# A change to a kernel

A Trainium2 kernel in raw Bass. Each change is traced through the code before it is run; then its result is given, and at the end why.

## The inputs

From the reference program:

~~~python
D_MODEL = 1024
BATCH = 1
SEQ = 256
DEPTH = 1
D_MIX = D_MODEL
D_CONV = D_MIX // 2
D_RET = D_MIX - D_CONV
N_RET_HEADS = 4
RET_HEAD_DIM = D_RET // N_RET_HEADS
CONV_WIDTH = 31
CHUNK = 128
D_FF = ((8 * D_MODEL // 3 + 255) // 256) * 256
D_PLE = 256
ROPE_BASE = 10000.0
EPS = 1e-6
D_IN = 2 * D_CONV + 4 * D_RET
DEPTH_2 = 2
GRID_W = 64
CTX_LEN = 256
N_MIXERS = 2
HEAD_DIM = 64
DA_HEADS = D_MODEL // (2 * HEAD_DIM)
NA_HEADS = D_MODEL // HEAD_DIM
NA_WIN_ROWS = 8
NA_WIN_COLS = 16
D_FF_2 = ((8 * D_MODEL + 3 * 256 - 1) // (3 * 256)) * 256
ROPE_THETA = 10000.0
Q_BLOCK = 128
_drawn_inputs = setup_inputs
def setup_inputs(seed=0):
    out = dict(first_inputs(seed))
    for name, value in second_inputs(seed + 1).items():
        if name != "x":
            out[name + "_2"] = value
    return out
def setup_inputs(seed=0):
    import zlib
    import numpy as np
    out = dict(_drawn_inputs(seed))
    spreads = {}
    factors = {'mix_pre_norm': 4.377,
     'conv_dw_b': 4.599,
     'conv_ln_w': 8.0,
     'conv_ln_b': 8.0,
     'mix_post_norm': 7.416,
     'ffn_pre_norm': 7.502,
     'ffn_post_norm': 8.0,
     'ple_post_norm': 8.0,
     'ada_b_2': 4.408,
     'norm_mix_2': 8.0,
     'norm_ffn_2': 5.067,
     'da_lambda_q1_2': 7.526,
     'da_lambda_k1_2': 8.0,
     'da_subln_2': 8.0,
     'na_rpb_2': 200.0,
     'norm_final_2': 23.274}
    for name, (base, spread) in spreads.items():
        noise = np.random.default_rng([zlib.crc32(name.encode()), seed]).standard_normal(out[name].shape)
        drawn = base * np.exp(spread * noise) if base else spread * noise
        out[name] = __import__('jax').numpy.asarray(drawn.astype(out[name].dtype))
    for name, factor in factors.items():
        out[name] = (out[name] * factor).astype(out[name].dtype)
    return out
~~~

## The kernel

This version passes the check below. Parts that the changes do not touch are left out, as marked.

~~~python
from contextlib import ExitStack
import numpy as np
import concourse.bass as bass
from concourse import mybir
F32 = mybir.dt.float32
F32R = mybir.dt.float32r
BF16 = mybir.dt.bfloat16
ALU = mybir.AluOpType
ACT = mybir.ActivationFunctionType
AX_X = mybir.AxisListType.X
P = 128
D = 1024
KT = D // P
SEQ = 256
NT = 2 * SEQ
FF = 2816
FT = FF // P
EPS = 1e-6
HALF = 4
SLOTS = 4
CONV_W = 31
CONV_T = 4
RET_H = 4
DA_H = 8
NA_H = 16
LAM_INIT = 0.2
NEG = -1.0e37
PHASES = [("in_u", 4), ("in_f", 6), ("in_v", 2), ("out", 4), ("gu", 22), ("dn", 12), ("pp", 1), ("pg", 4)]
for _l in range(2):
    PHASES += [(f"q{_l}", 4), (f"k{_l}", 4), (f"v{_l}", 4), (f"wo{_l}", 4), (f"gu{_l}", 22), (f"dn{_l}", 12)]
class Phase:
    def __init__(self, name, step0, steps, pair0):
        self.name, self.step0, self.steps, self.pair0 = name, step0, steps, pair0
        self.per_pair = 3 if name.startswith("dn") else 1
        self.body = 1 if name == "pp" else 2 * self.per_pair
        self.iters = steps // self.body
        self.pairs = 4 if name == "pp" else steps // self.per_pair
def plan():
    out, step, pair = {}, 0, 0
    for name, steps in PHASES:
        out[name] = ph = Phase(name, step, steps, pair)
        step += steps
        pair += ph.pairs
    return out, step
PH, STEPS = plan()
UNITS = 2 * STEPS
XL_COUNT = {"m0": 6 * KT, "f0": 8 * KT, "m1": 10 * KT, "f1": 11 * KT}
SUMMED = {"post1": "out", "fpost1": "dn", "ple1": "pg", "f0": "wo0", "m1": "dn0", "f1": "wo1", "final": "dn1"}
NORMS = ["pre1", "post1", "fpre1", "fpost1", "c0", "ple1", "m0", "f0", "m1", "f1", "final"]
PCOLS = [("mix_pre", KT), ("mix_post", KT), ("ffn_pre", KT), ("ffn_post", KT), ("ple_post", KT), ("final", KT),
         ("n_mix", 2 * KT), ("n_ffn", 2 * KT), ("ada_b", 96), ("conv_w", CONV_T * CONV_W), ("conv_b", CONV_T),
         ("ln_w", CONV_T), ("ln_b", CONV_T), ("subln", 1), ("lam", 256)]
PAT = {}
_at = 0
for _n, _w in PCOLS:
    PAT[_n] = (_at, _w)
    _at += _w
NPAR = _at
ADA_UNITS = 6 * D // P
ADA_SLOTS = 4
ADA_WOVEN = {"in_u": (3, 3, 0, 6)}
_at = 6
for _n, _per, _slots in (("out", 1, 2), ("gu", 1, 2), ("dn", 4, 4), ("pg", 2, 4), ("q0", 4, 4), ("k0", 3, 3), ("v0", 3, 3)):
    ADA_WOVEN[_n] = (_per, _slots, _at, _per * PH[_n].pairs)
    _at += _per * PH[_n].pairs
assert _at == 2 * ADA_UNITS and ADA_WOVEN["pg"][2] >= ADA_UNITS
def last_tenant(name, s):
    last = None
    for other, (_, slots, a0, units) in ADA_WOVEN.items():
        if other == name:
            return last
        if s < slots:
            last = max(a for a in range(a0, a0 + units) if (a - a0) % slots == s)
def slot_tenants(name, s):
    n = 0
    for other, (_, slots, _, units) in ADA_WOVEN.items():
        if other == name:
            return n
        n += units // slots if s < slots else 0
def build(nc, wall, wada, cond, xin, pin, par, tab, tab_ret, tab_rope, tab_mask, rpb, out):
    with ExitStack() as ctx:
        sems = {}
        def S(name):
            if name not in sems:
                sems[name] = ctx.enter_context(nc.semaphore(name))
            return sems[name]
        base = nc.sbuf_base
        base = (base + 31) // 32 * 32
        limit = nc.sbuf_usable_end
        arena_bytes = (limit - base) // 32 * 32
        ctx.enter_context(nc.sbuf_tensor("arena", [P, arena_bytes // 4], F32))
        cursor = [base]
        def at(name, shape, offset, dt=F32):
            size = 4 * int(np.prod(shape[1:]))
            assert offset + size <= base + arena_bytes, (name, offset + size - base - arena_bytes)
            return nc.alloc_sbuf_tensor_at(name, shape, dt, offset=offset)
        def sb(name, shape, dt=F32):
            o = cursor[0]
            cursor[0] = (o + 4 * int(np.prod(shape[1:])) + 31) // 32 * 32
            return at(name, shape, o, dt)
        class Region:
            def __init__(self, offset, size):
                self.o, self.end = offset, offset + size
            def take(self, name, shape, dt=F32):
                o = self.o
                self.o = (o + 4 * int(np.prod(shape[1:])) + 31) // 32 * 32
                assert self.o <= self.end, (name, self.o - self.end)
                return at(name, shape, o, dt)
        h = sb("h", [P, KT, NT])
        xs_at = cursor[0]
        xh = sb("xh", [P, KT, NT], F32R)
        xl = sb("xl", [P, KT, NT], F32R)
        y = sb("y", [P, KT, NT])
        y_at = cursor[0] - 4 * KT * NT
        raw = sb("raw", [P, SLOTS, HALF, 256])
        wh = sb("wh", [P, SLOTS, HALF, 256], F32R)
        wl = sb("wl", [P, SLOTS, HALF, 256], F32R)
        rstd = sb("rstd", [P, NT])
        prm = sb("prm", [P, NPAR])
        ones = sb("ones", [P, P])
        ident = sb("ident", [P, P])
        mod = sb("mod", [P, 2, 48, 2])
        gsc = sb("gsc", [P, 2, 2, KT, 2])
        lam4 = sb("lam4", [P, 8])
        eps = sb("eps", [P, 1])
        idle = sb("idle", [P, 1])
        big_at = cursor[0]
        BIG = 4 * FT * NT * 2
        assert big_at + BIG <= base + arena_bytes, big_at + BIG - base - arena_bytes
        sq = at("sq", [P, KT, NT], xs_at)
        fh = {SEQ: at("fh1", [P, FT, SEQ], big_at, F32R), NT: at("fh2", [P, FT, NT], big_at, F32R)}
        fl = {SEQ: at("fl1", [P, FT, SEQ], big_at + 4 * FT * SEQ, F32R),
              NT: at("fl2", [P, FT, NT], big_at + 4 * FT * NT, F32R)}
        sil = at("sil", [P, 2, NT], y_at)
        ft = at("ft", [P, 2, NT], y_at + 8 * NT)
        r = Region(big_at, BIG)
        u = r.take("u", [P, 16, SEQ])
        vb = r.take("vb", [P, 2, 512])
        up = r.take("up", [P, CONV_T, CONV_W - 1 + SEQ])
        cy = r.take("cy", [P, CONV_T, SEQ])
        sw = r.take("sw", [P, 8, SEQ])
        st = r.take("st", [P, RET_H, 384])
        on = r.take("on", [P, 2, RET_H, P])
        dt_ = r.take("dt_", [P, RET_H, 384])
        rcs = r.take("rcs", [P, 2, SEQ])
        ssq = r.take("ssq", [P, 8])
        csb = at("csb", [P, 2, D], big_at + BIG - 4 * D * (ADA_SLOTS + 2))
        ada = at("ada", [P, ADA_SLOTS, D], big_at + BIG - 4 * D * ADA_SLOTS)
        unread = nc.alloc_sbuf_tensor_at("unread", [P, D], BF16, offset=big_at + BIG - 4 * D * (ADA_SLOTS + 2) - 2 * D)
        assert r.o <= big_at + BIG - 4 * D * (ADA_SLOTS + 2) - 2 * D
        mix = at("mix", [P, KT, SEQ], y_at)
        r = Region(big_at, BIG)
        ptf = r.take("ptf", [P, 2, SEQ])
        pth = r.take("pth", [P, 2, SEQ], F32R)
        ptl = r.take("ptl", [P, 2, SEQ], F32R)
        ppo = r.take("ppo", [P, KT, SEQ])
        r = Region(big_at, BIG)
        qk = r.take("qk", [P, 2, KT, NT])
        vv = r.take("vv", [P, 4, D])
        rope = r.take("rope", [P, 2, SEQ])
        qkr = r.take("qkr", [P, 2, 2, NT])
        rtmp = r.take("rtmp", [P, 2, 2, SEQ])
        e2 = r.take("e2", [P, 2, 2, 512])
        pt = r.take("pt", [P, 2, 4, P])
        sm = r.take("sm", [P, 6, 16])
        osq = r.take("osq", [P, 2, P])
        ort = r.take("ort", [P, 4, DA_H])
        sww = at("sww", [P, 2, KT, SEQ], y_at)
        r = Region(big_at, BIG)
        q1 = r.take("q1", [P, KT, SEQ])
        k1 = r.take("k1", [P, KT, NT])
        v1 = r.take("v1", [P, 4, D])
        bias = r.take("bias", [P, 2, NA_H, SEQ])
        e1 = r.take("e1", [P, 2, 512])
        pt1 = r.take("pt1", [P, 2, 4, P])
        sm1 = r.take("sm1", [P, 8, 8])
        qks = r.take("qks", [P, 2, SEQ + NT])
        o1 = at("o1", [P, 2, D], y_at)
        mask = at("mask", [P, SEQ], y_at + 12 * D)
        ps = ctx.enter_context(nc.psum_tensor("ps", [P, 8, 512], F32))
        landed = [S(f"landed{k}") for k in range(SLOTS)]
        hi_ready, lo_ready = S("hi_ready"), S("lo_ready")
        units_done = S("units_done")
        ada_landed = [S(f"ada_landed{k}") for k in range(ADA_SLOTS)]
        ada_used = S("ada_used")
        bank_free = S("bank_free")
        def pair_banks(j, n, wide=False):
            if n == SEQ and wide:
                return ps[:, 2 * j:2 * j + 2, 0:SEQ]
            if n == SEQ:
                return ps[:, j, :].rearrange("p (a b) -> p a b", a=2)
            return ps[:, 2 * j:2 * j + 2, :]
        def tile_bank(j, o, n, wide=False):
            return ps[:, j, o * SEQ:o * SEQ + SEQ] if n == SEQ and not wide else ps[:, 2 * j + o, 0:n]
        csb_ps = (ps[:, 2:4, :], ps[:, 5:7, :])
        conv_ps = ps[:, 6:8, :].rearrange("p a (b c) -> p (a b) c", b=2)
        def par_ap(name, a=0, n=None):
            o, w = PAT[name]
            n = w - a if n is None else n
            return prm[:, o + a:o + a + n]
        def run(eng, ph, body, peel=0):
            if ph.iters - peel > 1:
                with eng.Fori(0, ph.iters - peel) as i:
                    body(i)
            elif ph.iters - peel == 1:
                body(0)
            for i in range(ph.iters - peel, ph.iters):
                body(i)
        def pair_done(eng, ph, i, pair):
            eng.wait_ge(units_done, i * (2 * ph.body) + (2 * ph.step0 + 2 * ph.per_pair * (pair + 1) + SLOTS))
        def steps(eng, iters, per, depth, step):
            for w in range(per):
                step(0, w)
            with eng.Fori(1, iters) as i:
                for w in range(per):
                    step(i, w)
            for w in range(depth):
                step(iters, w)
        def live(i, w, iters, per):
            return not isinstance(i, int) or 0 <= i * per + w < iters * per
        def square_sums(name, n):
            if n == SEQ:
                return sq[:, 0:2, SEQ:NT], sq[:, 2, SEQ:NT]
            home = sq if name == "m1" else y
            return home[:, 0:2, :], home[:, 2, :]
        def settled(eng):
            eng.wait_ge(S("x_in"), 16)
        class Link:
            def __init__(self, eng, name):
                self.eng, self.sem, self.n, self.off = eng, S(name), 0, 0
            def __call__(self, ins):
                self.n += 1
                ins.then_inc(self.sem, 1)
                self.eng.wait_ge(self.sem, self.off + self.n)
            def steps(self, iters, per, depth, links, step):
                def counted(i, w):
                    if not isinstance(i, int):
                        if w == 0:
                            self.n0, self.n = self.n, 0
                        self.off = i * links + (self.n0 - links)
                    step(i, w)
                    if not isinstance(i, int) and w == per - 1:
                        assert self.n == links, (self.n, links)
                        self.n, self.off = self.n0 + links * (iters - 1), 0
                steps(self.eng, iters, per, depth, counted)
        block = ctx.enter_context(nc.Block())
        @block.sync
        def _(sp):
            def load(u_, slot):
                sp.wait_ge(lo_ready, u_ + 1)
                sp.dma_start(raw[:, slot, :, :], wall[u_, :, :, :]).then_inc(landed[slot], 16)
            def load_ada(name, i, s):
                per, slots, a0, _ = ADA_WOVEN[name]
                n = 2 * per
                if s < slots and last_tenant(name, s) is not None:
                    sp.wait_ge(ada_used, last_tenant(name, s) + 1 + ADA_SLOTS)
                sp.wait_ge(ada_used, i * n + (a0 + s + 1 + ADA_SLOTS - slots))
                sp.dma_start(ada[:, s % slots, :], wada[i * n + (a0 + s), :, :]).then_inc(ada_landed[s % slots], 16)
            def stream(u0, u1, name=None):
                n = SLOTS if name is None else 4 * PH[name].per_pair
                a = 0 if name is None else 2 * ADA_WOVEN[name][0]
                if u1 - u0 >= n:
                    with sp.Fori(0, (u1 - u0) // n) as i:
                        for s in range(n):
                            load(i * n + (u0 + s), (u0 + s) % SLOTS)
                            for s_ in range(s * a // n, (s + 1) * a // n):
                                load_ada(name, i, s_)
                for u_ in range(u0 + (u1 - u0) // n * n, u1):
                    load(u_, u_ % SLOTS)
            sp.dma_start(h[:, :, 0:SEQ], xin[:, :, 0:SEQ]).then_inc(S("x_in"), 16)
            sp.dma_start(csb[:], bass.AP(cond.tensor, 0, [[0, P], [D, 2], [1, D]])).then_inc(S("cond_in"), 16)
            for s in range(2):
                load(s, s)
            sp.dma_start(prm[:], par).then_inc(S("prm_in"), 16)
            sp.dma_start(ident[:], tab).then_inc(S("tab_in"), 16)
            sp.dma_start(dt_[:], tab_ret[:, 0:RET_H * 384].rearrange("p (a b) -> p a b", a=RET_H))\
                .then_inc(S("ret_in"), 16)
            sp.dma_start(rcs[:], tab_ret[:, RET_H * 384:].rearrange("p (a b) -> p a b", a=2))\
                .then_inc(S("ret_in"), 16)
            for u_ in range(2, 2 * PH["in_u"].steps):
                load(u_, u_ % SLOTS)
                if u_ >= 2:
                    load_ada("in_u", 0, u_ - 2)
            sp.dma_start(h[:, :, SEQ:NT], xin[:, :, SEQ:NT]).then_inc(S("ctx_in"), 16)
            at_ = 2 * PH["in_u"].steps
            for name in list(ADA_WOVEN)[1:]:
                if at_ < 2 * PH[name].step0:
# ... lines 288 to 291 left out
            for k in range(0, KT, 4):
                sp.wait_ge(S("final_ready"), k + 4)
                sp.dma_start(out[:, k:k + 4, :], y[:, k:k + 4, 0:SEQ]).then_inc(S("stored"), 16)
            sp.wait_ge(S("stored"), 32)
        @block.gpsimd
        def _(pool):
            def low(u_, slot):
                pool.wait_ge(hi_ready, u_ + 1)
                nc.gpsimd.tensor_tensor(wl[:, slot, :, :], raw[:, slot, :, :], wh[:, slot, :, :].bitcast(F32),
                                        ALU.subtract).then_inc(lo_ready, 1)
# ... lines 302 to 304 left out
            def lows(u0, u1):
                with pool.Fori(0, (u1 - u0) // SLOTS) as i:
                    for s in range(SLOTS):
                        low(i * SLOTS + (u0 + s), (u0 + s) % SLOTS)
                for u_ in range(u0 + (u1 - u0) // SLOTS * SLOTS, u1):
                    low(u_, u_ % SLOTS)
# ... lines 311 to 325 left out
            pool.wait_ge(S("swap_in"), 8 * 16)
            pool.wait_ge(bank_free, PH["v0"].pair0 + 2)
            with pool.Fori(0, DA_H // 2) as i:
                for hh in range(2):
# ... lines 330 to 349 left out
        def _(act):
            def high(u_, n, slot):
                act.wait_ge(landed[slot], n * 16)
                act.wait_ge(units_done, u_ + 1)
                nc.scalar.activation(wh[:, slot, :, :], raw[:, slot, :, :], ACT.Copy).then_inc(hi_ready, 1)
            def high_step(ph, i, j):
                for half in range(2):
                    c = 2 * (ph.step0 + j + 1) + half
                    if isinstance(i, int) and c + 2 * ph.body * i >= UNITS:
                        return
                    high(i * (2 * ph.body) + c, i * (2 * ph.body // SLOTS) + (c // SLOTS + 1), c % SLOTS)
            def stream_only(ph, peel=0):
                def body(i):
                    for j in range(ph.body):
                        high_step(ph, i, j)
                run(act, ph, body, peel)
            preloads = [0]
            def preload(func):
                if preloads[0]:
                    act.wait_ge(S("preloaded"), preloads[0])
                nc.scalar.activation(idle[:], eps[:], func).then_inc(S("preloaded"), 1)
                preloads[0] += 1
            def root(name, n, t0=0):
                preload(ACT.Sqrt)
                act.wait_ge(S("sum_ready"), NORMS.index(name) + 1)
                nc.scalar.activation(rstd[:, t0:n], ps[:, 4, t0:n], ACT.Sqrt, scale=1.0 / D, bias=eps[:, 0:1])\
                    .then_inc(S("root_ready"), 1)
            def norm(name, src, n, h_count=None, t0=0):
                for k in range(KT):
                    if h_count is not None:
                        act.wait_ge(S("h_ready"), h_count + k + 1)
                    nc.scalar.activation(sq[:, k, t0:n], src[:, k, t0:n], ACT.Square).then_inc(S("sq_ready"), 1)
                root(name, n, t0)
            def split(sem, count0, src, n, scale=None):
                for k in range(KT):
                    act.wait_ge(S(sem), count0 + k + 1)
                    nc.scalar.activation(xh[:, k, 0:n], src[:, k, 0:n], ACT.Copy,
                                         scale=1.0 if scale is None else scale[:, k:k + 1]).then_inc(S("xh_ready"), 1)
            def split_shifted(count0, l, shift, n):
                for k in range(KT):
                    act.wait_ge(S("xr_ready"), count0 + k + 1)
                    for c in range(n // SEQ):
                        t = slice(c * SEQ, c * SEQ + SEQ)
                        nc.scalar.activation(xh[:, k, t], y[:, k, t], ACT.Identity,
                                             bias=mod[:, l, 8 * shift + k, c:c + 1]).then_inc(S("xh_ready"), 1)
# ... lines 395 to 399 left out
            act.wait_ge(S("cond_in"), 16)
            nc.scalar.activation(csb[:], csb[:], ACT.Silu).then_inc(S("cond_ready"), 1)
            act.wait_ge(S("consts"), 2)
            root("pre1", SEQ)
# ... lines 404 to 406 left out
            def take(ph, i, j, dst, src, func):
                pair_done(act, ph, i, j)
                act.wait_ge(bank_free, i * 2 + (ph.pair0 + j + 2))
                settled(act)
                nc.scalar.activation(dst, src, func).then_inc(bank_free, 1)
# ... lines 412 to 418 left out
            def take_qkg(i):
                gate = isinstance(i, int)
                if gate:
                    act.wait_ge(bank_free, PH["in_f"].pair0 + 4 + 2)
                    for half in range(2):
                        a, b = slice(64 * half, 64 * half + 64), slice(64 - 64 * half, 128 - 64 * half)
                        act.dma_start(sw[a, :, :], u[b, 4:12, :]).then_inc(S("ret_swap"), 16)
                for j in range(2):
                    high_step(PH["in_f"], i, j)
                    take(PH["in_f"], i, j, u[:, bass.ds(i * 4 + (2 * j + 4), 2), :], pair_banks(j, SEQ),
                         ACT.Silu if gate else ACT.Copy)
# ... lines 430 to 449 left out
            for c in range(CONV_T):
                nc.scalar.activation(mix[:, c, :], cy[:, c, :], ACT.Silu, scale=par_ap("ln_w", c, 1),
                                     bias=par_ap("ln_b", c, 1)).then_inc(S("mix_conv"), 1)
                act.wait_ge(S("mix_conv"), c + 1)
                nc.scalar.activation(xh[:, c, 0:SEQ], mix[:, c, :], ACT.Copy).then_inc(S("xh_ready"), 1)
            act.wait_ge(S("mix_ret"), 1)
            for c in range(CONV_T, KT):
                nc.scalar.activation(xh[:, c, 0:SEQ], mix[:, c, :], ACT.Copy).then_inc(S("xh_ready"), 1)
            act.wait_ge(S("cond_ready"), 1)
            act.wait_ge(S("ret_on"), 1)
            act.wait_ge(S("ln_root"), 1)
            for c in range(2):
                nc.scalar.activation(csb_ps[c], csb[:, c, :].rearrange("p (a b) -> p a b", a=2), ACT.Copy)\
                    .then_inc(S("cond_psum"), 1)
            stream_only(PH["out"])
            root("post1", SEQ)
            norm("fpre1", h, SEQ, 0)
            split("xr_ready", KT, y, SEQ, par_ap("ffn_pre"))
            def gate_up(ph, n, f0):
                def body(i):
                    for j in range(2):
                        high_step(ph, i, j)
                        pair_done(act, ph, i, j)
                        act.wait_ge(S("f_lo"), i * 2 + (f0 + j + 1))
                        nc.scalar.activation(sil[:, j, 0:n], tile_bank(j, 0, n), ACT.Silu).then_inc(S("silu_ready"), 1)
                        act.wait_ge(bank_free, i * 2 + (ph.pair0 + j + 3))
                        settled(act)
                        nc.scalar.activation(fh[n][:, i * 2 + j, :], ft[:, j, 0:n], ACT.Copy).then_inc(S("f_hi"), 1)
                preload(ACT.Silu)
                run(act, ph, body)
# ... lines 480 to 486 left out
            act.wait_ge(S("p_in"), 16)
            nc.scalar.activation(pth[:], ptf[:], ACT.Copy).then_inc(S("p_hi"), 1)
            high_step(PH["pp"], 0, 0)
            split("h_ready", KT, h, SEQ)
            def gate_e(i):
                ph = PH["pg"]
                for j in range(2):
                    high_step(ph, i, j)
                    pair_done(act, ph, i, j)
                    act.wait_ge(bank_free, i * 2 + (ph.pair0 + j + 1))
                    nc.scalar.activation(sil[:, j, :].rearrange("p (a b) -> p a b", a=2),
                                         pair_banks(j, SEQ), ACT.Sigmoid).then_inc(S("sigm_ready"), 1)
# ... lines 499 to 502 left out
            for l in range(2):
# ... lines 504 to 509 left out
                if l == 1:
                    act.wait_ge(S("xl_ready"), XL_COUNT["m1"])
                    act.dma_start(mask[:], tab_mask).then_inc(S("mask_in"), 16)
                    for t in range(2):
# ... lines 514 to 520 left out
                if l == 0:
                    act.wait_ge(bank_free, PH["v0"].pair0 + 2)
                    for b in range(4):
                        src, dst = slice(32 * b, 32 * b + 32), slice(32 * (b ^ 1), 32 * (b ^ 1) + 32)
# ... lines 525 to 528 left out
                if l == 0:
                    def exps(v, q, k3, r6):
                        act.wait_ge(S("pt_psum"), v + 1)
                        for m in range(2):
                            act.wait_ge(S("s_max"), v + 1)
                            for t in range(1 if k3 < 2 else 2):
                                c = slice(0, 512) if k3 < 2 else slice(t * 256, t * 256 + 256)
                                nc.scalar.activation(e2[:, q, m, c], ps[:, 2 * q + m, c], ACT.Exp, scale=0.125,
                                                     bias=sm[:, r6, 2 * t + m:2 * t + m + 1],
                                                     accum_out=sm[:, r6, 4 + 2 * t + m:5 + 2 * t + m])\
                                    .then_inc(S("e_ready"), 2 if k3 < 2 else 1)
                    def probs(v, q):
                        act.wait_ge(S("pt_psum"), v + 3)
                        act.wait_ge(S("pv_done"), v + 1)
                        nc.scalar.activation(pt[:, q, :, :], ps[:, 4 + q, :].rearrange("p (a b) -> p a b", a=4), ACT.Copy)\
                            .then_inc(S("pt_ready"), 1)
# ... lines 545 to 557 left out
                    def step(i, w):
                        if live(i, w - 4, DA_H // 2, 6):
                            u_ = w - 4
                            take_o(i * 6 + u_, i * 2 + u_ // 3, u_ % 2, u_ % 3, u_ % 6)
                        if live(i, w - 2, DA_H // 2, 6):
                            probs(i * 6 + (w - 2), w % 2)
                        if live(i, w, DA_H // 2, 6):
                            exps(i * 6 + w, w % 2, w % 3, w)
# ... lines 566 to 568 left out
                    for t in range(4):
                        for b in range(2):
                            act.wait_ge(S("o_t"), 2 * t + b + 1)
                            nc.scalar.activation(xh[:, 4 * b:4 * b + 4, t * P:t * P + P],
                                                 ps[:, b + 2 * (t % 2), :].rearrange("p (a b) -> p a b", a=4), ACT.Copy,
                                                 scale=par_ap("subln")).then_inc(S("oh_ready"), 1)
                else:
                    def nprobs(v, q):
                        act.wait_ge(S("npt_psum"), v + 3)
                        act.wait_ge(S("npv_done"), v + 1)
                        nc.scalar.activation(pt1[:, q, :, :], ps[:, 4 + q, :].rearrange("p (a b) -> p a b", a=4), ACT.Copy)\
                            .then_inc(S("npt_ready"), 1)
                    act.wait_ge(bank_free, PH["wo1"].pair0 + 2)
                    def step(i, w):
                        if live(i, w - 2, KT // 2, 8):
                            nprobs(i * 8 + (w - 2), w % 2)
                        if live(i, w, KT // 2, 8):
                            q = w % 2
                            act.wait_ge(S("npt_psum"), i * 8 + (w + 1))
                            act.wait_ge(S("ns_max"), i * 8 + (w + 1))
                            nc.scalar.activation(e1[:, q, :], ps[:, q, :], ACT.Exp, bias=sm1[:, w, 1:2],
                                                 accum_out=sm1[:, w, 2:3]).then_inc(S("ne_ready"), 1)
                    steps(act, KT // 2, 8, 2, step)
                    for t in range(2):
                        for b in range(2):
                            act.wait_ge(S("no_t"), 2 * t + b + 1)
                            nc.scalar.activation(xh[:, 4 * b:4 * b + 4, t * P:t * P + P].rearrange("p a (r c) -> p a r c", c=64),
                                                 ps[:, b + 2 * t, :].rearrange("p (a r c) -> p a r c", a=4, c=64)[:, :, :, ::-1],
                                                 ACT.Copy)\
                                .then_inc(S("oh_ready"), 1)
                n = NT if l == 0 else SEQ
                stream_only(PH[f"wo{l}"])
                root(f"f{l}", n)
                split_shifted((3 + 2 * l) * KT, l, 3, n)
                gate_up(PH[f"gu{l}"], n, FT * (l + 1))
                stream_only(PH[f"dn{l}"], peel=l)
            root("final", SEQ)
        @block.tensor
        def _(pe):
            def unit_ready(ph, i, j, half):
                c = 2 * (ph.step0 + j) + half
                pe.wait_ge(lo_ready, i * (2 * ph.body) + (c + 1 + SLOTS))
                return c % SLOTS
            def banks_ready(ph, i, pair):
                pe.wait_ge(bank_free, i * 2 + (ph.pair0 + pair + 1))
            def three(o, wa, wb, xa, xb, start, stop):
                nc.tensor.matmul(o, wa, xa, start=start, stop=False, skip_group_check=True)
                nc.tensor.matmul(o, wa, xb, start=False, stop=False, skip_group_check=True)
                return nc.tensor.matmul(o, wb, xa, start=False, stop=stop, skip_group_check=True)
            def features(ph, n, a=xh, b=xl, ktiles=KT, fresh=None, wide=False):
                def body(i):
                    for j in range(ph.body):
# ... lines 621 to 623 left out
                        for half in range(2):
                            slot = unit_ready(ph, i, j, half)
                            k0 = 2 * HALF * (j % ph.per_pair) + HALF * half
                            for o in range(2):
                                c = slice(o * P, o * P + P)
                                for kk in range(min(HALF, ktiles - k0)):
                                    k = k0 + kk
                                    if fresh and o == 0 and pair == 0:
                                        sem, n0, each = fresh
                                        pe.wait_ge(S(sem), n0 + each * (k + 1))
                                    mm = three(tile_bank(pair, o, n, wide), wh[:, slot, kk, c], wl[:, slot, kk, c],
                                               a[:, k, 0:n], b[:, k, 0:n], k == 0 and (n == NT or wide or o == 0), k == ktiles - 1)
                            mm.then_inc(units_done, 1)
                run(pe, ph, body)
# ... lines 638 to 732 left out
            for l in range(2):
# ... lines 734 to 739 left out
                if l == 0:
                    def scores(v, hh, k3, q):
# ... lines 742 to 752 left out
                        mm.then_inc(S("s_ready"), 1)
                    def turn(v, q):
                        pe.wait_ge(S("p_ready"), v + 1)
                        pe.wait_ge(S("pt_ready"), v + 1)
                        for t in range(4):
                            mm = nc.tensor.transpose(ps[:, 4 + q, t * P:t * P + P], e2[:, q, 0, t * P:t * P + P], ident[:])
                        mm.then_inc(S("pt_psum"), 1)
                    def values(v, head, k3, q):
                        pe.wait_ge(S("pt_ready"), v + 3)
                        pe.wait_ge(S("o_taken"), v + 1)
                        for t in range(1 if k3 < 2 else 2):
                            for c in range(4 if k3 < 2 else 2):
                                mm = nc.tensor.matmul(ps[:, 6 + q, t * P:t * P + P], pt[:, q, 2 * t + c, :],
                                                      vv[:, c if k3 < 2 else 2 + c, bass.ds(head * P, P)], start=c == 0,
                                                      stop=c == (3 if k3 < 2 else 1))
                        mm.then_inc(S("pv_done"), 1)
                    def step(i, w):
                        if live(i, w, DA_H // 2, 6):
                            if w % 3 == 0:
                                pe.wait_ge(S("qkr_ready"), i * 2 + (w // 3 + 1))
                            scores(i * 6 + w, w // 3, w % 3, w % 2)
                        if live(i, w - 2, DA_H // 2, 6):
                            turn(i * 6 + (w - 2), w % 2)
                        if live(i, w - 3, DA_H // 2, 6):
                            values(i * 6 + (w - 3), i * 2 + (w - 3) // 3, w % 3, (w - 3) % 2)
# ... lines 778 to 789 left out
                    def nturn(v, q):
                        pe.wait_ge(S("ne_ready"), v + 3)
                        pe.wait_ge(S("npt_ready"), v + 1)
                        for c in range(4):
                            mm = nc.tensor.transpose(ps[:, 4 + q, c * P:c * P + P], e1[:, q, c * P:c * P + P], ident[:])
                        mm.then_inc(S("npt_psum"), 1)
                    def nvalues(v, tile, q):
                        pe.wait_ge(S("npt_ready"), v + 3)
                        pe.wait_ge(S("no_taken"), v + 1)
                        for c in range(4):
                            mm = nc.tensor.matmul(ps[:, 6 + q, 0:P], pt1[:, q, c, :],
                                                  v1[:, c, bass.ds(tile * P, P)], start=c == 0, stop=c == 3)
                        mm.then_inc(S("npv_done"), 1)
# ... lines 803 to 830 left out
        def _(dve):
            link = Link(dve, "dve_link")
            V = nc.vector
# ... lines 834 to 839 left out
                V.tensor_tensor(y[:, m, 0:64], par_ap("lam", 128 * m, 64), par_ap("lam", 128 * m + 64, 64), ALU.mult)\
# ... lines 841 to 844 left out
            def recip(name, n, t0=0):
                dve.wait_ge(S("root_ready"), NORMS.index(name) + 1)
                link(V.reciprocal(rstd[:, t0:n], rstd[:, t0:n]))
            def lagged(first, then, lag):
                for k in range(KT + lag):
                    if k < KT:
                        first(k)
                    if k >= lag:
                        then(k - lag)
            def scale_in(src, n, gain):
                def scaled(k):
                    V.tensor_tensor(y[:, k, 0:n], src[:, k, 0:n], rstd[:, 0:n], ALU.mult).then_inc(S("xr_ready"), 1)
                def low(k):
                    xh_count[0] += 1
                    dve.wait_ge(S("xh_ready"), xh_count[0])
                    V.scalar_tensor_tensor(xl[:, k, 0:n], y[:, k, 0:n], gain[:, k:k + 1], xh[:, k, 0:n].bitcast(F32),
                                           ALU.mult, ALU.subtract).then_inc(S("xl_ready"), 1)
                lagged(scaled, low, 2)
            def modulate(l, w, n):
                parts = [slice(c * SEQ, c * SEQ + SEQ) for c in range(n // SEQ)]
                def scaled(k):
                    for c, t in enumerate(parts):
                        ins = V.scalar_tensor_tensor(y[:, k, t], h[:, k, t], gsc[:, l, w, k, c:c + 1], rstd[:, t],
                                                     ALU.mult, ALU.mult)
                    ins.then_inc(S("xr_ready"), 1)
                def low(k):
                    for c, t in enumerate(parts):
                        xh_count[0] += 1
                        dve.wait_ge(S("xh_ready"), xh_count[0])
                        V.scalar_tensor_tensor(xl[:, k, t], y[:, k, t], mod[:, l, 24 * w + k, c:c + 1],
                                               xh[:, k, t].bitcast(F32), ALU.add, ALU.subtract).then_inc(S("xl_ready"), 1)
                lagged(scaled, low, 2)
            mod_flat = mod[:].rearrange("p l t c -> p (l t) c")
            def condition(ph, i, j):
                if ph.name not in ADA_WOVEN:
                    return
                per, slots, a0, _ = ADA_WOVEN[ph.name]
                in_psum = ph.name in ("out", "gu", "dn", "pg")
                if in_psum:
                    dve.wait_ge(S("cond_psum"), 2)
                for s in range(per * j, per * j + per):
                    dve.wait_ge(ada_landed[s % slots],
                                i * (16 * 2 * per // slots) + 16 * (slot_tenants(ph.name, s % slots) + s // slots + 1))
                    at_ = bass.ds(i * (2 * per) + (a0 + s), 1)
                    dve.wait_ge(ada_used, i * (2 * per) + (a0 + s + ADA_SLOTS))
                    both = [csb_ps[c] if in_psum else csb[:, c, :].rearrange("p (a b) -> p a b", a=2) for c in range(2)]
                    junk = unread[:].rearrange("p (a b) -> p a b", a=2)
                    unit = ada[:, s % slots, :].rearrange("p (a b) -> p a b", a=2)
                    V.scalar_tensor_tensor(junk, unit, 1.0, both[0], ALU.mult, ALU.mult,
                                           accum_out=mod_flat[:, at_, 0]).then_inc(S("ada_half"), 1)
                    dve.wait_ge(S("ada_half"), i * (2 * per) + (a0 + s + 1))
                    ins = V.scalar_tensor_tensor(junk, unit, 1.0, both[1], ALU.mult, ALU.mult,
                                                 accum_out=mod_flat[:, at_, 1])
                    ins.then_inc(ada_used, 1)
            def modulation(l):
                dve.wait_ge(ada_used, (l + 1) * ADA_UNITS + ADA_SLOTS)
                bias_ = par_ap("ada_b", l * ADA_UNITS, ADA_UNITS)
                link(V.tensor_tensor(mod[:, l, :, :], mod[:, l, :, :],
                                     bias_.unsqueeze(2).to_broadcast([P, ADA_UNITS, 2]), ALU.add))
                for w, name in enumerate(("n_mix", "n_ffn")):
                    V.scalar_tensor_tensor(gsc[:, l, w, :, :], mod[:, l, 8 + 24 * w:16 + 24 * w, :], 1.0,
                                           par_ap(name, l * KT, KT).unsqueeze(2).to_broadcast([P, KT, 2]),
                                           ALU.add, ALU.mult).then_inc(S("gsc_ready"), 1)
                dve.wait_ge(S("gsc_ready"), 2 * (l + 1))
            def low_of(src, n):
                for k in range(KT):
                    xh_count[0] += 1
                    dve.wait_ge(S("xh_ready"), xh_count[0])
                    V.tensor_tensor(xl[:, k, 0:n], src[:, k, 0:n], xh[:, k, 0:n].bitcast(F32), ALU.subtract)\
                        .then_inc(S("xl_ready"), 1)
            def add_normed(src, gain):
                def scaled(k):
                    V.scalar_tensor_tensor(src[:, k, 0:SEQ], src[:, k, 0:SEQ], gain[:, k:k + 1], rstd[:, 0:SEQ],
                                           ALU.mult, ALU.mult).then_inc(S("post_scaled"), 1)
                def add(k):
                    post[0] += 1
                    dve.wait_ge(S("post_scaled"), post[0])
                    V.tensor_tensor(h[:, k, 0:SEQ], h[:, k, 0:SEQ], src[:, k, 0:SEQ], ALU.add).then_inc(S("h_ready"), 1)
                lagged(scaled, add, 1)
            def clear_sums(name, n):
                if name is not None:
                    V.memset(square_sums(name, n)[1], 0.0).then_inc(S("acc_ready"), 1)
            def add_squares(name, n, ph, i, j, src):
                if name is None:
                    return
                m = list(SUMMED).index(name)
                new, acc = square_sums(name, n)
                dve.wait_ge(bank_free, i * 2 + (ph.pair0 + j + 3))
                dve.wait_ge(S("acc_ready"), i * 4 + (9 * m + 2 * j + 1))
                V.tensor_tensor(new, src, src, ALU.mult).then_inc(S("sq_new"), 1)
                dve.wait_ge(S("sq_new"), i * 2 + (4 * m + j + 1))
                V.tensor_tensor(acc, acc, new[:, 0, :], ALU.add).then_inc(S("acc_ready"), 1)
                dve.wait_ge(S("acc_ready"), i * 4 + (9 * m + 2 * j + 2))
                V.tensor_tensor(acc, acc, new[:, 1, :], ALU.add).then_inc(S("acc_ready"), 1)
            post = [0]
            def take(ph, n, dst, falling=False, norm=None, scale=1.0, wide=False):
                def body(i):
                    for j in range(2):
                        condition(ph, i, j)
                        pair_done(dve, ph, i, j)
                        src, to = pair_banks(j, n, wide), dst[:, bass.ds(i * 4 + 2 * j, 2), 0:n]
                        if falling:
                            src = src.rearrange("p a (r c) -> p a r c", c=64)[:, :, :, ::-1]
                            to = to.rearrange("p a (r c) -> p a r c", c=64)
                        V.tensor_scalar(to, src, scale, None, ALU.mult).then_inc(bank_free, 1)
                        add_squares(norm, n, ph, i, j, to)
                clear_sums(norm, n)
                run(dve, ph, body)
            def take_tokens(ph, tiles, dst):
                def body(i):
                    for j in range(2):
                        condition(ph, i, j)
                        pair_done(dve, ph, i, j)
                        V.tensor_scalar(dst[:, :, bass.ds(i * 512 + 256 * j, 256)],
                                        ps[:, 2 * j:2 * j + tiles // 2, :].rearrange("p a (b c) -> p (a b) c", b=2),
                                        1.0, None, ALU.mult).then_inc(bank_free, 1)
                run(dve, ph, body)
            def take_gated(ph, n, l, w, norm):
                def body(i):
                    for j in range(2):
                        pair_done(dve, ph, i, j)
                        for o in range(2):
                            for c in range(n // SEQ):
                                t = slice(c * SEQ, c * SEQ + SEQ)
                                k = i * 4 + (2 * j + o)
                                g = mod[:, l, bass.ds(i * 4 + (2 * j + o + 16 + 24 * w), 1), c:c + 1].rearrange("p a b -> p (a b)")
                                hk = h[:, bass.ds(k, 1), t].rearrange("p a b -> p (a b)")
                                ins = V.scalar_tensor_tensor(hk, tile_bank(j, o, n)[:, t], g, hk, ALU.mult, ALU.add)
                        ins.then_inc(bank_free, 1)
                        add_squares(norm, n, ph, i, j, h[:, bass.ds(i * 4 + 2 * j, 2), 0:n])
                clear_sums(norm, n)
                run(dve, ph, body)
            def gate_up(ph, n, f0):
                def body(i):
                    for j in range(2):
                        condition(ph, i, j)
                        dve.wait_ge(S("f_lo"), i * 2 + (f0 + j + 1))
                        dve.wait_ge(S("silu_ready"), i * 2 + (f0 + j + 1))
                        V.tensor_tensor(ft[:, j, 0:n], sil[:, j, 0:n], tile_bank(j, 1, n), ALU.mult).then_inc(bank_free, 1)
                        dve.wait_ge(S("f_hi"), i * 2 + (f0 + j + 1))
                        f1 = bass.ds(i * 2 + j, 1)
                        V.tensor_tensor(fl[n][:, f1, :].rearrange("p a b -> p (a b)"), ft[:, j, 0:n],
                                        fh[n][:, f1, :].rearrange("p a b -> p (a b)").bitcast(F32),
                                        ALU.subtract).then_inc(S("f_lo"), 1)
                run(dve, ph, body)
# ... lines 990 to 1067 left out
            def gated_e(i):
                ph = PH["pg"]
                for j in range(2):
                    condition(ph, i, j)
                    dve.wait_ge(S("sigm_ready"), i * 2 + (j + 1))
                    pp2 = ppo[:, bass.ds(i * 4 + 2 * j, 2), :]
                    V.tensor_tensor(pp2, pp2, sil[:, j, :].rearrange("p (a b) -> p a b", a=2), ALU.mult).then_inc(bank_free, 1)
                    add_squares("ple1", SEQ, ph, i, j, pp2)
# ... lines 1076 to 1113 left out
                    def step(i, w):
                        if live(i, w - 1, DA_H // 2, 6):
                            combine(i * 6 + (w - 1), (w - 1) % 2, (w - 1) % 3, (w - 1) % 6)
                        if live(i, w, DA_H // 2, 6):
                            maxima(i * 6 + w, w % 2, w % 3, w)
# ... lines 1119 to 1143 left out
                    def nmax(i, w):
                        q, t, r8 = w % 2, w % 2, w
                        dve.wait_ge(S("ns_ready"), i * 8 + (w + 9))
                        head = bass.ds(i * 4 + w // 2, 1)
                        link(V.tensor_tensor(ps[:, q, 0:SEQ], ps[:, q, 0:SEQ], bias[:, t, head, :].rearrange("p a b -> p (a b)"),
                                             ALU.add))
                        link(V.tensor_reduce(sm1[:, r8, 0:1], ps[:, q, :], AX_X, ALU.max))
                        V.tensor_scalar(sm1[:, r8, 1:2], sm1[:, r8, 0:1], -1.0, None, ALU.mult).then_inc(S("ns_max"), 1)
                    def ntake(i, w):
                        q, t, r8, hh = w % 2, w % 2, w % 8, w // 2 % 2
                        dve.wait_ge(S("npv_done"), i * 8 + (w + 3))
                        link(V.reciprocal(sm1[:, r8, 3:4], sm1[:, r8, 2:3]))
                        V.tensor_scalar(o1[:, t, bass.ds(i * 256 + (w // 2) * 64, 64)], ps[:, 6 + q, hh * 64:hh * 64 + 64], sm1[:, r8, 3:4], None,
                                        ALU.mult).then_inc(S("no_taken"), 1)
                    def step(i, w):
                        if live(i, w - 4, KT // 2, 8):
                            ntake(i, w - 4)
                        if live(i, w, KT // 2, 8):
                            nmax(i, w)
# ... lines 1163 to 1179 left out
def tiles_of(w):
    k, n = w.shape
    w = w.reshape(k // 1024, 2, HALF, P, n // 256, 256)
    return np.ascontiguousarray(w.transpose(4, 0, 1, 3, 2, 5)).reshape(-1, P, HALF, 256)
def feature_tiles(v):
    return np.ascontiguousarray(v.T.reshape(-1, P, v.shape[0]).transpose(1, 0, 2))
def gate_up_tiles(g, u):
    both = np.stack([g.reshape(D, FT, P), u.reshape(D, FT, P)], axis=2)
    return tiles_of(both.reshape(D, 2 * FF))
def down_tiles(w):
    padded = np.zeros((3 * 1024, D), w.dtype)
    padded[:FF] = w
    return tiles_of(padded)
def shape_tables():
# ... lines 1194 to 1213 left out
    rope_[:, 0] = np.tile(np.cos(half), (2, 1))
    rope_[:, 1] = np.tile(np.sin(half) * sign, (2, 1))
# ... lines 1216 to 1218 left out
    mask_ = np.tile(np.where(inside, 0.0, NEG)[::-1], (2, 4)).astype(f)
    return tab, ret, rope_, mask_
def axial_order():
    one = np.concatenate([np.arange(0, 16), np.arange(32, 48), np.arange(16, 32), np.arange(48, 64)])
    return (np.arange(0, D, 64)[:, None] + one[None, :]).ravel()
def kernel(**inputs):
# ... lines 1225 to 1239 left out
        gu = g["ffn_w_gate_up_2"][l]
        parts += [gate_up_tiles(gu[:, :FF], gu[:, FF:]), down_tiles(g["ffn_w_down_2"][l])]
    wall = np.concatenate(parts)
    wada = g["ada_w_2"].transpose(0, 2, 1).reshape(2 * ADA_UNITS, P, D)
# ... lines 1244 to 1246 left out
    lam = np.concatenate([g["da_lambda_q1_2"][0], g["da_lambda_k1_2"][0], g["da_lambda_q2_2"][0], g["da_lambda_k2_2"][0]])
# ... lines 1248 to 1261 left out
    for name in arrays:
        a = arrays[name] = np.ascontiguousarray(arrays[name])
        args.append(nc.dram_tensor(name, a.shape, mybir.dt.from_np(a.dtype), kind="ExternalInput").ap())
    args.append(nc.dram_tensor("out_0", (P, KT, SEQ), F32, kind="ExternalOutput").ap())
# ... lines 1266 to 1270 left out
~~~

## The check

Each version is built for the chip and then run in the instruction-level simulator with its race detector on. The run must end, and the outputs must be finite and agree with the reference within bounds. A version can fail by a data race, a semaphore race, a deadlock, NaN or inf, wrong values, a read of memory that it has not written, or a refusal by the build. The simulator fills memory that was never written with NaN and refuses most reads of bytes that still belong to an earlier tile.

## Change 1, to the kernel above

~~~diff
--- before.py
+++ after.py
@@ -60,7 +60,7 @@
 ADA_SLOTS = 4
 ADA_WOVEN = {"in_u": (3, 3, 0, 6)}
 _at = 6
-for _n, _per, _slots in (("out", 1, 2), ("gu", 1, 2), ("dn", 4, 4), ("pg", 2, 4), ("q0", 4, 4), ("k0", 3, 3), ("v0", 3, 3)):
+for _n, _per, _slots in (("out", 1, 2), ("gu", 1, 2), ("dn", 4, 4), ("pg", 1, 2), ("gu0", 2, 2)):
     ADA_WOVEN[_n] = (_per, _slots, _at, _per * PH[_n].pairs)
     _at += _per * PH[_n].pairs
 assert _at == 2 * ADA_UNITS and ADA_WOVEN["pg"][2] >= ADA_UNITS
@@ -116,7 +116,6 @@
         wh = sb("wh", [P, SLOTS, HALF, 256], F32R)
         wl = sb("wl", [P, SLOTS, HALF, 256], F32R)
         rstd = sb("rstd", [P, NT])
-        prm = sb("prm", [P, NPAR])
         ones = sb("ones", [P, P])
         ident = sb("ident", [P, P])
         mod = sb("mod", [P, 2, 48, 2])
@@ -127,6 +126,8 @@
         big_at = cursor[0]
         BIG = 4 * FT * NT * 2
         assert big_at + BIG <= base + arena_bytes, big_at + BIG - base - arena_bytes
+        prm_at = (big_at + BIG + 31) // 32 * 32
+        prm = at("prm", [P, NPAR], prm_at)
         sq = at("sq", [P, KT, NT], xs_at)
         fh = {SEQ: at("fh1", [P, FT, SEQ], big_at, F32R), NT: at("fh2", [P, FT, NT], big_at, F32R)}
         fl = {SEQ: at("fl1", [P, FT, SEQ], big_at + 4 * FT * SEQ, F32R),
@@ -144,10 +145,12 @@
         dt_ = r.take("dt_", [P, RET_H, 384])
         rcs = r.take("rcs", [P, 2, SEQ])
         ssq = r.take("ssq", [P, 8])
-        csb = at("csb", [P, 2, D], big_at + BIG - 4 * D * (ADA_SLOTS + 2))
-        ada = at("ada", [P, ADA_SLOTS, D], big_at + BIG - 4 * D * ADA_SLOTS)
-        unread = nc.alloc_sbuf_tensor_at("unread", [P, D], BF16, offset=big_at + BIG - 4 * D * (ADA_SLOTS + 2) - 2 * D)
-        assert r.o <= big_at + BIG - 4 * D * (ADA_SLOTS + 2) - 2 * D
+        csb = at("csb", [P, 2, D], big_at + BIG - 8 * D)
+        ada = at("ada", [P, ADA_SLOTS, D], big_at + BIG - 8 * D - 4 * D * ADA_SLOTS)
+        ada_late = at("ada_late", [P, 2, D], y_at + 8 * D)
+        spare = (prm_at + 4 * PAT["lam"][0] + 31) // 32 * 32
+        unread = nc.alloc_sbuf_tensor_at("unread", [P, D], BF16, offset=spare)
+        assert r.o <= big_at + BIG - 8 * D - 4 * D * ADA_SLOTS and spare + 2 * D <= base + arena_bytes
         mix = at("mix", [P, KT, SEQ], y_at)
         r = Region(big_at, BIG)
         ptf = r.take("ptf", [P, 2, SEQ])
@@ -165,6 +168,7 @@
         sm = r.take("sm", [P, 6, 16])
         osq = r.take("osq", [P, 2, P])
         ort = r.take("ort", [P, 4, DA_H])
+        assert r.o <= big_at + BIG - 8 * D
         sww = at("sww", [P, 2, KT, SEQ], y_at)
         r = Region(big_at, BIG)
         q1 = r.take("q1", [P, KT, SEQ])
@@ -193,6 +197,9 @@
         def tile_bank(j, o, n, wide=False):
             return ps[:, j, o * SEQ:o * SEQ + SEQ] if n == SEQ and not wide else ps[:, 2 * j + o, 0:n]
         csb_ps = (ps[:, 2:4, :], ps[:, 5:7, :])
+        csb_late = (ps[:, 4:6, :], ps[:, 6:8, :])
+        def ada_slot(name, s):
+            return ada_late[:, s, :] if name == "gu0" else ada[:, s, :]
         conv_ps = ps[:, 6:8, :].rearrange("p a (b c) -> p (a b) c", b=2)
         def par_ap(name, a=0, n=None):
             o, w = PAT[name]
@@ -255,7 +262,9 @@
                 if s < slots and last_tenant(name, s) is not None:
                     sp.wait_ge(ada_used, last_tenant(name, s) + 1 + ADA_SLOTS)
                 sp.wait_ge(ada_used, i * n + (a0 + s + 1 + ADA_SLOTS - slots))
-                sp.dma_start(ada[:, s % slots, :], wada[i * n + (a0 + s), :, :]).then_inc(ada_landed[s % slots], 16)
+                if name == "gu0" and s == 0:
+                    sp.wait_ge(S("xl_ready"), XL_COUNT["f0"])
+                sp.dma_start(ada_slot(name, s % slots), wada[i * n + (a0 + s), :, :]).then_inc(ada_landed[s % slots], 16)
             def stream(u0, u1, name=None):
                 n = SLOTS if name is None else 4 * PH[name].per_pair
                 a = 0 if name is None else 2 * ADA_WOVEN[name][0]
@@ -263,7 +272,11 @@
                     with sp.Fori(0, (u1 - u0) // n) as i:
                         for s in range(n):
                             load(i * n + (u0 + s), (u0 + s) % SLOTS)
-                            for s_ in range(s * a // n, (s + 1) * a // n):
+                            if name == "gu0":
+                                turn = ((), (0,), (1,), (2, 3))[s]
+                            else:
+                                turn = range(s * a // n, (s + 1) * a // n)
+                            for s_ in turn:
                                 load_ada(name, i, s_)
                 for u_ in range(u0 + (u1 - u0) // n * n, u1):
                     load(u_, u_ % SLOTS)
@@ -600,6 +613,10 @@
                 stream_only(PH[f"wo{l}"])
                 root(f"f{l}", n)
                 split_shifted((3 + 2 * l) * KT, l, 3, n)
+                if l == 0:
+                    for c in range(2):
+                        nc.scalar.activation(csb_late[c], csb[:, c, :].rearrange("p (a b) -> p a b", a=2), ACT.Copy)\
+                            .then_inc(S("cond_psum"), 1)
                 gate_up(PH[f"gu{l}"], n, FT * (l + 1))
                 stream_only(PH[f"dn{l}"], peel=l)
             root("final", SEQ)
@@ -879,17 +896,18 @@
                 if ph.name not in ADA_WOVEN:
                     return
                 per, slots, a0, _ = ADA_WOVEN[ph.name]
-                in_psum = ph.name in ("out", "gu", "dn", "pg")
+                in_psum = ph.name != "in_u"
                 if in_psum:
-                    dve.wait_ge(S("cond_psum"), 2)
+                    dve.wait_ge(S("cond_psum"), 4 if ph.name == "gu0" else 2)
+                home = csb_late if ph.name == "gu0" else csb_ps
                 for s in range(per * j, per * j + per):
                     dve.wait_ge(ada_landed[s % slots],
                                 i * (16 * 2 * per // slots) + 16 * (slot_tenants(ph.name, s % slots) + s // slots + 1))
                     at_ = bass.ds(i * (2 * per) + (a0 + s), 1)
                     dve.wait_ge(ada_used, i * (2 * per) + (a0 + s + ADA_SLOTS))
-                    both = [csb_ps[c] if in_psum else csb[:, c, :].rearrange("p (a b) -> p a b", a=2) for c in range(2)]
+                    both = [home[c] if in_psum else csb[:, c, :].rearrange("p (a b) -> p a b", a=2) for c in range(2)]
                     junk = unread[:].rearrange("p (a b) -> p a b", a=2)
-                    unit = ada[:, s % slots, :].rearrange("p (a b) -> p a b", a=2)
+                    unit = ada_slot(ph.name, s % slots).rearrange("p (a b) -> p a b", a=2)
                     V.scalar_tensor_tensor(junk, unit, 1.0, both[0], ALU.mult, ALU.mult,
                                            accum_out=mod_flat[:, at_, 0]).then_inc(S("ada_half"), 1)
                     dve.wait_ge(S("ada_half"), i * (2 * per) + (a0 + s + 1))
~~~

### Trace

1. Hunks in order.
- `ADA_WOVEN`: `pg` becomes (1, 2), `gu0` (2, 2) is added, and `q0`, `k0`, `v0` go.
- `prm` moves from the cursor to `prm_at`, behind BIG.
- `csb` moves to BIG-8192, `ada` to BIG-24576, `ada_late` is placed at `y_at + 8 * D`, and `unread` goes over the `lam` columns of `prm`. Asserts are changed or added.
- `csb_late` is PSUM banks 4:6 and 6:8; `ada_slot` picks the buffer.
- SP: `load_ada` waits for `xl_ready` at `gu0` s == 0, and `turn` orders the loads.
- ACT: two copies of `csb` to `csb_late` with `cond_psum` increments.
- DVE: `condition` waits for 4 in `gu0` and reads `csb_late` and `ada_late`.

2. Unit counts. `_at`=6; out 4 gives 10; gu 22 gives 32; dn 4*4 gives 48; pg 1*4 gives 52; gu0 2*22 gives 96. The assert wants 96, and `ADA_WOVEN["pg"][2]`=48 >= 48. Layer 0's 48 units are therefore still complete after dn.

3. Space, in bytes from `base`. h, xh, xl, y take 65536; raw, wh, wl take 49152 (114688); rstd 2048 (116736); ones and ident 1024 (117760); mod 768, gsc 256, lam4 32, eps 32, idle 32 give 118880. BIG=90112 ends at 208992, which is `prm_at`. The columns before `lam` number 48+32+96+124+12+1=313, so NPAR=569 and `prm` ends at 211268. `spare` = 208992 + 1280 = 210272, and `unread` ends at 212320. The old total was 211296. The Trainium skill's SBUF page gives about 208 KiB usable, 212992 bytes, leaving 672 less whatever `nc.sbuf_base` takes. That base is not printed; a few small constants fit. A small risk of refusal remains.

4. Region asserts. First region: u 16384, vb 4096, up 4576, cy 4096, sw 8192, st 6144, on 4096, dt_ 6144, rcs 2048, ssq 32 sum to 55808, against 90112-8192-16384=65536. Attention 0: qk 32768, vv 16384, rope 2048, qkr 8192, rtmp 4096, e2 8192, pt 4096, sm 384, osq 1024, ort 128 sum to 77312, against 81920. Both asserts hold.

5. Does `csb` at [81920, 90112) survive until the late copy? fh1 and fl1 end at 45056, ppo and its neighbours stay under 16384, attention 0 ends at 77312. fl2 starts at 45056 with 2048 bytes per tile, so tile 18 is the first over `csb`. That write is by DVE in `gu0` at i=9, long after DVE passed `dve.wait_ge(S("cond_psum"), 4 ...)`, which follows both ACT reads. It survives.

6. `ada` at [65536, 81920) now overlaps e2, pt, sm, osq and ort. Its last users are the pg units 48 to 51. They are consumed by DVE in pg, before the attention phases produce scores. No `ada` load is issued after that, since gu0 uses `ada_late`.

7. `unread` over `lam`. It starts at column 320, above the subln column 312, so live parameters are untouched. The reader is `V.tensor_tensor(y[:, m, 0:64], par_ap("lam", ...` at the top of the DVE program, ahead of any `condition`. Its result goes to y and then presumably lam4; lines 841 to 844 are left out. No printed line reads `lam` afterwards.

8. `ada_late` at y+8192..16384 is y tiles 4 to 7. sil is y+0..4096 and ft is y+4096..8192, so neither overlaps it. Who still holds y tiles 4 to 7? ACT `split_shifted` and DVE `low` in `modulate`. Increments of `xl_ready`: pre1 8, mix 8, fpre1 8, low_of 8 =32; m0 adds 16 =48=6*KT; f0 adds 16 =64=8*KT. So `XL_COUNT["f0"]` is the end count, and each `low` has waited for `xh_ready`, which covers the ACT reads. The m1 squares go to `sq`, not y. The later y writes, in m1's `modulate`, come after DVE finished gu0, and the mask DMA waits for m1's count. This closes.

9. Could the SP wait hang the weight stream? In gu0, `turn` is (), (0,), (1,), (2, 3). gu0's step0 is 71, so its units start at 142. ACT's `high_step` runs one step ahead: wo0's last step needs units 142 and 143 landed before ACT reaches `root("f0")`. SP issues load(142) at s=0 and load(143) at s=1, and only then waits for `xl_ready` 64. ACT can go on, f0 completes, and the wait ends.

10. Loop i=0. Unit 52: last tenant of slot 0 is 50, waits 55 and 55. Unit 53: waits 56. After load(145), unit 54 needs 52+2+1+4-2=57, meaning unit 52 used, and unit 55 needs 58. DVE uses 52 and 53 at the head of (0,0), needing only the landings and `cond_psum` 4. ACT (0,0) needs highs 144 and 145, both loaded earlier. ACT (0,1) needs 146 and 147, which follow unit 55's load: available.
i=1: unit 56 precedes load(148) and needs 59, unit 54 used at the head of DVE (0,1). DVE gets there with ACT (0,0) alone. Unit 57 precedes load(149) and needs 60, also from (0,1). ACT (1,0) then has 148 and 149. Units 58 and 59 need 61 and 62 from the head of DVE (1,0), which requires units 56 and 57, already issued, and ACT (0,1). A middle trip repeats this. The last, i=10, loads units 92 to 95, with 44 weight units / 4 = 11 trips. No cycle.

11. Landing counts. Slot 0 tenants before pg: 2+2+11+4=19; before gu0: 21. gu0 s=0 waits 32*i + 16*22, s=2 waits 32*i + 16*23; two tenants per slot per trip match. For pg, slot 0 waits 16*i + 320. A slot's next DMA waits until its previous tenant was used, so two DMAs never share one count in flight.

12. pg now waits for more: unit 48 needs 51, unit 46 used in dn's last `condition`. It is issued after load(103), and the pp and dn weights precede it, so dn can finish. This closes. The q0 to wo0 weights, 32 units, must go through the gap branch `if at_ < 2*PH[name].step0`; its body is in lines 288 to 291, left out, but that branch already served earlier gaps.

13. PSUM. gu0 has n=NT, so `tile_bank` gives banks 0 to 3. Banks 4 to 7 receive `csb_late`. Bank 4 held the f0 sum: ACT read it in `root`, then waited for `xr_ready`, which follows DVE's `root_ready` wait. Banks 5 to 7 held attention products, consumed before the `oh_ready` work and wo0. The next PE write to bank 4 is the m1 sum (norm_sum is partly left out), which takes the accumulated squares of dn0, made by DVE after gu0's reads. ACT writes fp32, as the PSUM page requires. Each DVE instruction has one PSUM tensor input, the page's maximum, and an SBUF one.

14. `cond_psum` reaches 3 only after DVE has run f0's `modulate`, so the waits for 2 are past. `modulation(1)` needs `ada_used` 100, reached at gu0's end. Its call is in left-out lines. `modulation(l)` fits the per-layer loop, and layer 1's values are first needed at m1.

15. Weighing: no printed line gives a fault. The riskiest new access is the DMA into `ada_late` over y tiles 4 to 7, closed by `sp.wait_ge(S("xl_ready"), XL_COUNT["f0"])`. The remaining doubts are the 672 bytes of slack and the unseen place of `modulation(1)`. The forecast is that the version passes.

Verdict before the run: it passes the check (chance of passing: 87 in 100).

### Result

The version passed the check. It also gave the right result on a Trainium2 chip.

## Why change 1 passed

A near version deadlocked:

~~~text
DeadlockException: Deadlock detected!
simulate(): machine quiescent with 53 timeline(s) still parked — deadlock:
  core 0 I-2090: parked on SemWait { wait: SyncWait { sync_type: semaphore, id: 103, ant_name: Some("landed3"), wait_mode: sem_ge_reg, wait_value: None, wait_reg: Some("Activation_tmp_2069") }, receive_overhead_ns: 4 }
  core 0 I-5005: parked on SemWait { wait: SyncWait { sync_type: semaphore, id: 119, ant_name: Some("xl_ready"), wait_mode: sem_ge_imm, wait_value: Some(50), wait_reg: None }, receive_overhead_ns: 29 }
~~~

From that version to this one:

~~~diff
--- before.py
+++ after.py
@@ -150,5 +150,4 @@
         ada_late = at("ada_late", [P, 2, D], y_at + 8 * D)
         spare = (prm_at + 4 * PAT["lam"][0] + 31) // 32 * 32
-        spare = (prm_at + 4 * PAT["lam"][0] + 31) // 32 * 32
         unread = nc.alloc_sbuf_tensor_at("unread", [P, D], BF16, offset=spare)
         assert r.o <= big_at + BIG - 8 * D - 4 * D * ADA_SLOTS and spare + 2 * D <= base + arena_bytes
@@ -274,5 +273,9 @@
                         for s in range(n):
                             load(i * n + (u0 + s), (u0 + s) % SLOTS)
-                            for s_ in range(s * a // n, (s + 1) * a // n):
+                            if name == "gu0":
+                                turn = ((), (0,), (1,), (2, 3))[s]
+                            else:
+                                turn = range(s * a // n, (s + 1) * a // n)
+                            for s_ in turn:
                                 load_ada(name, i, s_)
                 for u_ in range(u0 + (u1 - u0) // n * n, u1):
~~~

The most fragile place is the hand-over from wo0 to `gu0` on SP. The first `gu0` load of `ada_late` must wait for `xl_ready` 64, since `ada_late` lies over y tiles 4 to 7. DVE's `low` raises `xl_ready`, and it can reach 64 only after ACT's `root("f0")` and `split_shifted`. ACT runs these after wo0's last `high_step`, which needs weight units 142 and 143 landed.

`turn = ((), (0,), (1,), (2, 3))[s]` issues load(142) and load(143) before that wait. The near version used `range(s * a // n, (s + 1) * a // n)`. With a = 4 and n = 4 this puts ada unit 52 at s = 0, between the two weight loads. Unit 143 goes to slot 3.

The message fits. An Activation wait on `landed3`, with its value in a register, is likely the one in wo0's loop. The other wait, `xl_ready` 50, is likely PE's first f0 wait, 48 + 2. SP, in between, would be held at `XL_COUNT["f0"]` = 64; the printed lines of the message do not show it. The deciding rule comes from the code: SP runs its waits in program order, so a wait must not stand before a load that its own producer needs. The duplicate `spare` line is inert.

The trace in hindsight. The forecast was right. Step 9 decided it: it placed load(142) and load(143) ahead of the wait for 64 and named ACT's need for both, which is the cycle that the near run shows. Step 14 has one false statement: "reaches 3 only after DVE has run f0's `modulate`". ACT's copies follow `xr_ready` only, so `low` of k = 5 to 7 may still be pending. The waits for 2 are past all the same. The other recounted sums stand, among them 212320 bytes, 21 tenants and `ada_used` 100.

The result settles the doubt over the 672 bytes and the place of `modulation(1)`. Steps 7, 12, 13 and 14 leaned partly on left-out lines.

To carry over. When a wait is added inside a queue that also carries a prefetched stream, list which later loads on that queue the awaited producer needs, and check that they are issued before the wait.
